# A change to a kernel

A Trainium2 kernel in raw Bass. Each change is traced through the code before it is run; then its result is given, and at the end why.

## The inputs

From the reference program:

~~~python
D_MODEL = 1024
BATCH = 1
SEQ = 256
DEPTH = 2
N_MEM = 256
D_MIX = D_MODEL
HGRN_DK = 128
HGRN_DV = 128
HGRN_WIDTH = D_MIX // 2
HGRN_HEADS = HGRN_WIDTH // HGRN_DV
HGRN_KW = HGRN_HEADS * HGRN_DK
FOX_DH = 64
FOX_WIDTH = D_MIX - HGRN_WIDTH
FOX_HEADS = FOX_WIDTH // FOX_DH
CHUNK = 64
Q_BLOCK = 128
D_FF = 2816
CROSS_HEADS = 4
CROSS_DH = D_MODEL // CROSS_HEADS
EPS = 1e-6
N_IN = 2 * HGRN_KW + 2 * HGRN_WIDTH + 3 * FOX_WIDTH + FOX_HEADS
HEAD_DIM = 64
ROPE_THETA = 500000.0
ROT_DIMS = HEAD_DIM // 4
NORM_EPS = 1e-6
MASK_BIG = 1e30
NSA_HEADS = 8
NSA_KV_GROUPS = 2
NSA_HPG = NSA_HEADS // NSA_KV_GROUPS
CMP_LEN = 32
CMP_STRIDE = 16
CMP_HIDDEN = 2 * HEAD_DIM
SEL_LEN = 64
SEL_TOPN = 16
SEL_LOCAL = 2
WIN_LEN = 512
DIL_HEADS = 8
DIL_PAIRS = ((128, 1), (512, 4), (2048, 16))
MLA_HEADS = 16
MLA_Q_RANK = 256
MLA_KV_RANK = 128
MLA_NOPE = 64
MLA_ROPE = 32
MLA_V = 64
NSA_Q_W = NSA_HEADS * HEAD_DIM
NSA_KV_W = NSA_KV_GROUPS * HEAD_DIM
NSA_GATE_W = 3 * NSA_HEADS
def setup_inputs(seed=0):
    out = dict(first_inputs(seed))
    for name, value in second_inputs(seed + 1).items():
        if name != "x":
            out[name + "_2"] = value
    return out
def setup_inputs(seed=0):
    import zlib
    import numpy as np
    out = dict(_drawn_inputs(seed))
    spreads = {}
    factors = {'cross_norm': 7.37,
     'mem_norm': 4.362,
     'ffn1_norm_2': 4.638,
     'ffn2_norm_2': 5.34,
     'mix_norm_2': 5.552,
     'nsa_cmp_pos_k_2': 8.0,
     'mla_q_norm_2': 8.0,
     'mla_kv_norm_2': 8.0,
     'final_norm_2': 8.08,
     'nsa_cmp_pos_v_2': 2.952}
    for name, (base, spread) in spreads.items():
        noise = np.random.default_rng([zlib.crc32(name.encode()), seed]).standard_normal(out[name].shape)
        drawn = base * np.exp(spread * noise) if base else spread * noise
        out[name] = jnp.asarray(drawn.astype(out[name].dtype))
    for name, factor in factors.items():
        out[name] = (out[name] * factor).astype(out[name].dtype)
    return out
~~~

## The kernel

This version passes the check below. Parts that the changes do not touch are left out, as marked.

~~~python
import numpy as np
import concourse.bass as bass
from concourse import mybir
F32 = mybir.dt.float32
F32R = mybir.dt.float32r
ALU = mybir.AluOpType
ACTF = mybir.ActivationFunctionType
AX = mybir.AxisListType
P = 128
D = 1024
S = 256
NT = S // P
KT = D // P
# ... lines 14 to 34 left out
SLOT = KT * 512
# ... lines 36 to 77 left out
class Signal:
    counting = True
    def __init__(self, nc, name, by=1):
        self.sem, self.by = nc.alloc_semaphore(name), by
        self.value, self.raised = {}, 0
    def __getitem__(self, key):
        return self.sem, self.value.get(key, 0) if Signal.counting else self.value[key]
    def tick(self, key):
        self.raised += self.by
        if Signal.counting:
            assert key not in self.value, key
            self.value[key] = self.raised
        assert self.value[key] == self.raised, key
        return self.sem, self.by
# ... lines 92 to 118 left out
def program(nc, a, c, out):
    def sb(name, shape):
        return nc.alloc_sbuf_tensor(name, shape, F32)
    psum = nc.alloc_psum_tensor("psum", [P, 8, 512], F32)
# ... lines 123 to 134 left out
    ARENA = 26 * 1024 + 256
# ... lines 136 to 142 left out
    arena, arena_r = place("arena", [P, ARENA])
    hT, heads_hi = place("heads_hi", [P, KT, S])
# ... lines 145 to 149 left out
    ring, ring_r = place("ring", [P, 2, SLOT])
    OUT_PARTS = ARENA - 4 * KT // 2 * 512
# ... lines 152 to 157 left out
    signals = []
    def signal(name, by=1):
        signals.append(Signal(nc, name, by))
        return signals[-1]
    x_in, mem_in, setup_in = signal("x_in", 16), signal("mem_in", 16), signal("setup_in", 16)
    mix_in, wide_in, stored = signal("mix_in", 16), signal("wide_in", 16), signal("stored", 16)
    ring_in = [signal(f"ring_in{s}", 16) for s in range(2)]
    gu_in = [signal(f"gu_in{s}", 16) for s in range(2)]
    dn_in = [signal(f"dn_in{s}", 16) for s in range(2)]
    x_new, squared, mean_square, rms, hat_done = (signal(n) for n in ("x_new", "squared", "mean_square", "rms", "hat_done"))
    turned, h_hi, h_lo, h_act, h_dve = (signal(n) for n in ("turned", "h_hi", "h_lo", "h_act", "h_dve"))
    gu_hi, gu_lo, dn_hi, dn_lo = (signal(n) for n in ("gu_hi", "gu_lo", "dn_hi", "dn_lo"))
    gu_done, gu_cross, gu_sum, dn_done = signal("gu_done"), signal("gu_cross"), signal("gu_sum"), signal("dn_done")
    gated, combined, hid_hi_done, hid_lo_done = (signal(n) for n in ("gated", "combined", "hid_hi", "hid_lo"))
    product, product_out = signal("product"), signal("product_out")
    mem_ready, mem_turned, mem_T = signal("mem_ready"), signal("mem_turned"), signal("mem_T")
    setup_pe, setup_act, setup_dve, setup_pool = (signal(f"setup_{n}") for n in ("pe", "act", "dve", "pool"))
    gates_act, gates_dve, keys_done, zeroed, head_rms = (signal(n) for n in ("gates_act", "gates_dve", "keys_done", "zeroed", "head_rms"))
    spread, spread_relu, spread_exp, spread_q, spread_sum = (signal(n) for n in ("spread", "spread_relu", "spread_exp", "spread_q", "spread_sum"))
    picked, diag_sum, diag_done = (signal(n) for n in ("picked", "diag_sum", "diag_done"))
    lin_scored, lin_added, lin_summed, lin_out = (signal(n) for n in ("lin_scored", "lin_added", "lin_summed", "lin_out"))
    oh_act, oh_done, fox_z, fox_u, fox_c = (signal(n) for n in ("oh_act", "oh_done", "fox_z", "fox_u", "fox_c"))
    scored, masked, biased, exped, summed, gate_in, scaled = (signal(n) for n in ("scored", "masked", "biased", "exped", "summed", "gate_in", "scaled"))
    prob_turned, prob_T, weighed = signal("prob_turned"), signal("prob_T"), signal("weighed")
# ... lines 182 to 187 stand in the diff
    even_pe, even_pos, even_gate, even_sig, even_hid = (signal(f"even_{n}") for n in ("pe", "pos", "gate", "sig", "hid"))
    even_kv, even_pc, even_exp = (signal(f"even_{n}") for n in ("kv", "pc", "exp"))
    mla_pe, kr_in = signal("mla_pe"), signal("kr_in")
    latent_sq, latent_mean, latent_rms, latent_hat, latent_act, latent_dve = (signal(f"latent_{n}") for n in ("sq", "mean", "rms", "hat", "act", "dve"))
    turn, cycle, emptied_by = [0], [8], [None] * 8
    def bank(PE, emptied, b=None):
        if b is None:
            b = turn[0] % cycle[0]
            turn[0] += 1
        if emptied_by[b]:
            PE.wait_ge(*emptied_by[b])
        emptied_by[b] = emptied
        return b
    FFN_NORM = (0, 3, 4, 7, 9, 11, 12, 14)
    MIX_NORM = lambda l: 4 * l + 1
    CROSS_NORM = lambda l: 4 * l + 2
    END1, EVEN_NORM, MLA_NORM, END2 = 8, 10, 13, 15
    gain_of = {}
    for l in range(DEPTH):
        for n, g in ((4 * l, 0), (4 * l + 1, 1), (4 * l + 2, 2), (4 * l + 3, 4)):
            gain_of[n] = lambda k, g=g, l=l: gains[:, g, l, k:k + 1]
        for n, g in ((FFN_NORM[4 + 2 * l], 5), ((EVEN_NORM, MLA_NORM)[l], 6), (FFN_NORM[5 + 2 * l], 7)):
            gain_of[n] = lambda k, g=g, l=l: gains[:, g, l, k:k + 1]
    ffn_w = [tuple(a[f"ffn{n}_w_{part}"][l] for part in ("gate", "up", "down")) for l in range(DEPTH) for n in (1, 2)]
# ... lines 212 to 233 left out
    def pe_turn(PE, n, emptied):
        for k0 in range(0, KT, 4):
            PE.wait_ge(*hat_done[n, 0])
            banks = [bank(PE, emptied(k)) for k in range(k0, k0 + 4)]
# ... lines 238 to 243 left out
    turned_at, product_at, misc_at, out_at, heads_at, score_at = {}, {}, {}, {}, {}, {}
    prob_at, mem_at, rot_at, diag_at, lin_at = {}, {}, {}, {}, {}
    def act_parts(ACT, n, hi):
        for k in range(KT):
            ACT.wait_ge(*turned[n, k])
            ACT.activation(hi[:, k, :], psum[:, turned_at[n, k], 0:S], ACTF.Copy,
                           scale=gain_of[n](k)).then_inc(*h_hi.tick((n, k)))
    def dve_parts(DVE, n, hi, lo):
        for k in range(KT):
            DVE.wait_ge(*h_hi[n, k])
            DVE.scalar_tensor_tensor(lo[:, k, :], psum[:, turned_at[n, k], 0:S], gain_of[n](k), hi[:, k, :].bitcast(F32),
                                     ALU.mult, ALU.subtract).then_inc(*h_lo.tick((n, k)))
    def act_plain(ACT, n):
        for k in range(0, KT, 2):
            ACT.wait_ge(*turned[n, k])
            ACT.activation(hT[:, k, :], psum[:, turned_at[n, k], 0:S], ACTF.Copy,
                           scale=gain_of[n](k)).then_inc(*h_act.tick((n, k)))
    def dve_plain(DVE, n):
        for k in range(1, KT, 2):
            DVE.wait_ge(*turned[n, k])
            DVE.tensor_scalar(hT[:, k, :], psum[:, turned_at[n, k], 0:S], gain_of[n](k), None,
# ... lines 265 to 269 left out
    LOADS += [("even", w) for w in ("kv", "w", "c", "qb", "kb", "vb", "wo0", "wo1")]
    LOADS += [("mla", w) for w in ("in", "uq", "wo0", "wo1")]
    slot_of = {name: n % 2 for n, name in enumerate(LOADS)}
    def weights(name, k, n, of=None):
        return (of or ring)[:, slot_of[name], 0:k * n].rearrange("p (k n) -> p k n", k=k)
    def sp_load(SP, name, src, emptied=None):
        if emptied:
            SP.wait_ge(*emptied)
        SP.dma_start(weights(name, src.shape[1], src.shape[2]), src).then_inc(*ring_in[slot_of[name]].tick(name))
    def loaded(name):
        return ring_in[slot_of[name]][name]
    take = carve(arena_r, ARENA)
# ... lines 282 to 321 left out
    def act_gu_hi(ACT, f, b, j):
        s = b % 2
        ACT.wait_ge(*gu_in[s][f, b, 1])
        ACT.activation(gu_hi_t[:, s, j, :], flat(gu_w[:, s, j, :, :]), ACTF.Copy).then_inc(*gu_hi.tick((f, b, j)))
    def dve_gu_lo(DVE, f, b, j):
        s = b % 2
        DVE.wait_ge(*gu_hi[f, b, j])
        DVE.tensor_tensor(gu_lo_t[:, s, j, :], flat(gu_w[:, s, j, :, :]), gu_hi_t[:, s, j, :].bitcast(F32),
                          ALU.subtract).then_inc(*gu_lo.tick((f, b, j)))
    def act_dn_hi(ACT, f, b):
        s = b % 2
        ACT.wait_ge(*dn_in[s][f, b])
        ACT.activation(dn_hi_t[:, s, :], dn_w[:, s, :], ACTF.Copy).then_inc(*dn_hi.tick((f, b)))
    def dve_dn_lo(DVE, f, b):
        s = b % 2
        DVE.wait_ge(*dn_hi[f, b])
        DVE.tensor_tensor(dn_lo_t[:, s, :], dn_w[:, s, :], dn_hi_t[:, s, :].bitcast(F32),
                          ALU.subtract).then_inc(*dn_lo.tick((f, b)))
# ... lines 340 to 349 left out
    def pe_ffn(PE, f):
# ... lines 351 to 353 left out
        for b in range(FB):
            s = b % 2
            for j in range(2):
                g = bank(PE, gu_sum[f, b], GU[s][j])
# ... lines 358 to 372 left out
    def pe_down(PE, f, b):
        s, last = b % 2, b == FB - 1
        if b == 0:
            for i in range(NT):
                for half in range(2):
                    bank(PE, x_new[FFN_NORM[f] + 1, i, half], ACC[2 * i + half])
        PE.wait_ge(*dn_lo[f, b])
        PE.wait_ge(*hid_lo_done[f, b])
        for i in range(NT):
            for p, (l, r) in enumerate(((hid_hi_t, dn_hi_t), (hid_hi_t, dn_lo_t), (hid_lo_t, dn_hi_t))):
# ... lines 383 to 390 left out
    def act_ffn(ACT, f):
# ... lines 392 to 396 left out
        for b in range(FB):
            s = b % 2
            ACT.wait_ge(*gu_done[f, b])
            ACT.activation(cross_t[:, s, :, :], psum[:, GU[s][0]:GU[s][1] + 1, S:2 * S], ACTF.Copy).then_inc(*gu_cross.tick((f, b)))
# ... lines 401 to 405 left out
            ACT.activation(hid_hi_t[:, s, :], hidden[:, s, :], ACTF.Copy).then_inc(*hid_hi_done.tick((f, b)))
# ... lines 407 to 414 left out
    def dve_ffn(DVE, f):
# ... lines 416 to 420 left out
        for b in range(FB):
# ... lines 422 to 430 left out
            DVE.tensor_tensor(hid_lo_t[:, s, :], hidden[:, s, :], hid_hi_t[:, s, :].bitcast(F32),
                              ALU.subtract).then_inc(*hid_lo_done.tick((f, b)))
# ... lines 433 to 445 left out
    def out_hi_part(at, ch):
        if at == MIX_PARTS and ch == 0:
            return flat(hat_r[:, :, :]).rearrange("p (k n) -> p k n", k=kc)
        return arena_r[:, at + ch * kc * 512:at + (ch + 1) * kc * 512].rearrange("p (k n) -> p k n", k=kc)
# ... lines 450 to 454 left out
    def out_chunk(st, ch, of=None):
        return weights(out_load(st, ch // 2), KT, 512, of)[:, (ch % 2) * kc:(ch % 2 + 1) * kc, :]
    def act_out_hi(ACT, st, at, ch):
        ACT.wait_ge(*loaded(out_load(st, ch // 2)))
        ACT.activation(out_hi_part(at, ch), out_chunk(st, ch), ACTF.Copy).then_inc(*out_hi.tick((st, ch)))
    def dve_out_lo(DVE, st, at, ch):
        DVE.wait_ge(*out_hi[st, ch])
        DVE.tensor_tensor(out_chunk(st, ch, ring_r), out_chunk(st, ch), out_hi_part(at, ch).bitcast(F32),
                          ALU.subtract).then_inc(*out_lo.tick((st, ch)))
    def pe_out(PE, st, n, at, ready, *between):
        for m, (i, ch) in enumerate(OUT_ORDER):
# ... lines 466 to 468 left out
            if ch % 2 == 0:
                out_at[st, i, half] = bank(PE, x_new[n, i, half], 2 * half + i)
            PE.wait_ge(*store_lo[st, ready[ch % 2]])
            PE.wait_ge(*out_lo[st, ch])
            for p, (h, w) in enumerate(((head_hi, out_hi_part(at, ch)), (head_hi, out_chunk(st, ch, ring_r)), (head_lo, out_hi_part(at, ch)))):
# ... lines 474 to 478 left out
    def act_out(ACT, n, next_ffn=None):
        for m, (i, ch) in enumerate(OUT_ORDER):
# ... lines 481 to 485 left out
    def dve_out(DVE, st, n, next_ffn=None):
        for m, (i, ch) in enumerate(OUT_ORDER):
# ... lines 488 to 503 left out
    def act_store(ACT, st, k, n, ready, gain=1.0):
        ACT.wait_ge(*ready)
        ACT.activation(head_hi(st, k, n), psum[:, heads_at[st, k], 0:n * S], ACTF.Copy, scale=gain).then_inc(*store_hi.tick((st, k)))
    def dve_store(DVE, st, k, n, gain=1.0):
        DVE.wait_ge(*store_hi[st, k])
        DVE.scalar_tensor_tensor(head_lo(st, k, n), psum[:, heads_at[st, k], 0:n * S], gain, head_hi(st, k, n).bitcast(F32),
                                 ALU.mult, ALU.subtract).then_inc(*store_lo.tick((st, k)))
# ... lines 511 to 515 left out
    def pe_pair_scores(PE, A, s, parts):
        banks = score_at[A, s] = [bank(PE, masked[A, s], s % 2 * 2 + e) for e in range(2)]
        for i, (at, w) in enumerate(SEGS):
# ... lines 519 to 525 left out
    def dve_pair_max(DVE, A, s, room, mask, scale):
# ... lines 527 to 530 left out
        for e in range(2):
            for i, (at, w) in enumerate(SEGS):
# ... lines 533 to 537 left out
    def act_pair_exp(ACT, A, s, room):
        r = s % 3
        ACT.wait_ge(*biased[A, s])
        for e in range(2):
            for i, (at, w) in enumerate(SEGS):
# ... lines 543 to 545 left out
    def dve_pair_diag(DVE, A, s, room, gate=None):
# ... lines 547 to 559 left out
    def pe_pair_turn(PE, A, s, room):
        r = s % 3
        banks = [bank(PE, prob_T[A, s], 4 + e) for e in range(2)]
# ... lines 563 to 568 left out
    def act_pair_T(ACT, A, s, room):
# ... lines 570 to 572 left out
        ACT.activation(room["pT"][:, s % 2], psum[:, 4:6, 0:W_PAIR], ACTF.Copy).then_inc(*prob_T.tick((A, s)))
    def pe_pair_weigh(PE, A, s, room, tile, v, first=True, last=True, more=None, b=6):
        PE.wait_ge(*prob_T[A, s])
        if first:
            heads_at[A, tile] = bank(PE, store_lo[A, tile], b)
# ... lines 578 to 587 left out
    def pe_project_T(PE, key, w, c0, m, src, emptied, norm=None, n_k=KT, b=None):
        b = product_at[key] = bank(PE, emptied, b)
# ... lines 590 to 593 left out
        t.then_inc(*product.tick(key))
    def pe_project_N(PE, key, w, c0, n, i, src, emptied, norm=None, b=None):
        b = product_at[key] = bank(PE, emptied, b)
        for k in range(KT):
            if norm is not None:
                PE.wait_ge(*plain_done(norm, k))
            t = PE.matmul(psum[:, b, 0:n], src[:, k, i * P:(i + 1) * P], w[:, k, c0:c0 + n], start=(k == 0), stop=(k == KT - 1))
        t.then_inc(*product.tick(key))
    def act_product(ACT, key, dst, m, n, fn=ACTF.Copy):
        ACT.wait_ge(*product[key])
        ACT.activation(dst, psum[0:m, product_at[key], 0:n], fn).then_inc(*product_out.tick(key))
    def pe_mem_turn(PE, l):
        PE.wait_ge(*mem_ready["hat"])
        for kt in range(KT):
            b = mem_at[l, kt] = bank(PE, mem_T[l, kt])
# ... lines 609 to 611 left out
    def act_mem_T(ACT, l):
        for kt in range(KT):
            ACT.wait_ge(*mem_turned[l, kt])
            ACT.activation(memT[:, kt, :], psum[:, mem_at[l, kt], 0:S], ACTF.Copy,
                           scale=gains[:, 3, l, kt:kt + 1]).then_inc(*mem_T.tick((l, kt)))
    def pe_mem_k(PE, l, n):
        w = (l, f"wk{n // 4}")
        PE.wait_ge(*mem_T[l, KT - 1])
        PE.wait_ge(*loaded(w))
        pe_project_T(PE, (l, "mk", n), weights(w, KT, 512), (n % 4) * P, P, memT, product_out[l, "mk", n])
    def pe_mem_v(PE, l, n, b=None):
        w = (l, f"wv{n // 2}")
        PE.wait_ge(*loaded(w))
        pe_project_N(PE, (l, "mv", n), weights(w, KT, 512), 0, 512, n % 2, memT, product_out[l, "mv", n], b=b)
# ... lines 626 to 655 left out
    fm_parts, fox_pick = arena_r[0:104, fox_at:fox_at + S], arena_r[0:104, fox_at + S:fox_at + S + 8]
# ... lines 657 to 669 left out
    def sp_hybrid(SP, l):
# ... lines 671 to 677 left out
        sp_load(SP, (l, "q"), part("q"), product[l, "mk", 3])
        sp_load(SP, (l, "hg"), part("hg"), product[l, "z", 3])
        sp_load(SP, (l, "vh"), part("vh"), product[l, "q", 3])
        sp_load(SP, (l, "vf"), part("vf"), product[l, "hg", 1])
        sp_load(SP, (l, "qf"), part("qf"), product[l, "vh", 1])
        sp_load(SP, (l, "kf"), part("kf"), product[l, "vf", 1])
        sp_load(SP, (l, "fg"), part("fg", HEADS_F), product[l, "qf", 3])
        sp_load(SP, (l, "wk1"), half("cross_wk", 1), product[l, "kf", 3])
        sp_load(SP, (l, "wv0"), half("cross_wv", 0), product[l, "fg", 0])
        sp_load(SP, (l, "wo0"), half("w_out", 0), product[l, "mk", 7])
        sp_load(SP, (l, "wo1"), half("w_out", 1), product[l, "mv", 1])
        sp_load(SP, (l, "wv1"), half("cross_wv", 1), out_done[("mix", l), 1, 1])
        sp_load(SP, (l, "wq0"), half("cross_wq", 0), out_done[("mix", l), 3, 1])
        sp_load(SP, (l, "wq1"), half("cross_wq", 1), product[l, "mv", 3])
        sp_load(SP, (l, "co0"), half("cross_wo", 0), product[l, "cq", 3])
        sp_load(SP, (l, "co1"), half("cross_wo", 1), product[l, "cq", 7])
        sp_ffn_start(SP, f + 1, weighed[("cross", l), CROSS_HEADS - 1])
        sp_ffn_split(SP, f + 1, 0)
    def pe_job(PE, l, part, j):
# ... lines 697 to 701 left out
        if j == 0:
            PE.wait_ge(*loaded((l, part)))
        emptied = fox_z[l] if part == "fg" else product_out[l, part, j]
        if part in ("vf", "vh", "hg"):
            pe_project_N(PE, (l, part, j), weights((l, part), KT, 512), 0, 512, j, hT, emptied, n)
        elif part == "fg":
            pe_project_T(PE, (l, part, j), weights((l, part), KT, HEADS_F), 0, HEADS_F, hT, emptied, n)
        else:
            pe_project_T(PE, (l, part, j), weights((l, part), KT, 512), j * P, P, hT, emptied, n)
    def pe_hybrid(PE, l):
# ... lines 712 to 720 left out
        for step in range(len(SPREAD) + 1):
# ... lines 722 to 733 left out
        PE.wait_ge(*product_out[l, "kf", 3])
# ... lines 735 to 739 left out
        for step in range(1, n_pairs + 1):
# ... lines 741 to 753 left out
    def pe_diagonal_sums(PE, l, s):
        r = s % 2
        b = diag_at[l, s] = bank(PE, picked[l, s], 6 + s % 2)
# ... lines 757 to 760 left out
    def pe_linear_scores(PE, l, h):
        b = lin_at[l, h] = bank(PE, lin_added[l, h], 4 + h % 2)
# ... lines 763 to 780 left out
    def pe_linear_sums(PE, l, h, b=None):
        dst, vs = aT[:, h % 2, :], slice(h * P, (h + 1) * P)
        PE.wait_ge(*lin_added[l, h])
        PE.wait_ge(*product_out[l, "vh", 1])
        b = lin_at[l, h, "out"] = bank(PE, lin_out[l, h], b)
# ... lines 786 to 789 left out
    def pe_linear_heads(PE, l):
        st = ("mix", l)
        PE.wait_ge(*oh_done[l, "scaled"])
        for k in range(0, HEADS_H, 2):
            b = heads_at[st, k] = bank(PE, store_lo[st, k], 6 + k // 2)
# ... lines 795 to 798 left out
    def act_job(ACT, l, part, j):
# ... lines 800 to 810 left out
        elif part in ("vf", "vh", "hg"):
            act_product(ACT, (l, part, j), {"vf": vf, "vh": vh, "hg": hg}[part][:, j, :], P, 512, ACTF.Silu if part == "hg" else ACTF.Copy)
        else:
            act_product(ACT, (l, part, j), {"z": hy_z, "q": hy_q, "qf": qf, "kf": kf}[part][:, j, :], P, S,
                        ACTF.Silu if part == "q" else ACTF.Copy)
    def act_hybrid(ACT, l):
# ... lines 817 to 824 left out
        ACT.wait_ge(*product_out[l, "z", 3])
        ACT.activation(flat(hy_u), flat(hy_z), ACTF.Abs).then_inc(*gates_act.tick((l, "abs")))
        ACT.wait_ge(*gates_act[l, "abs"])
        ACT.activation(flat(hy_u), flat(hy_u), ACTF.Exp, scale=-1.0).then_inc(*gates_act.tick((l, "exp")))
# ... lines 829 to 836 left out
        for dst, key in ((q1, "q1"), (q2, "q2")):
            ACT.wait_ge(*gates_dve[l, key])
            ACT.activation(flat(dst), flat(dst), ACTF.Exp).then_inc(*gates_act.tick((l, key)))
        for I in range(1, BL // CH):
# ... lines 841 to 849 left out
        for step in range(len(SPREAD)):
# ... lines 851 to 866 left out
        for step in range(1, n_pairs + 2):
# ... lines 868 to 881 left out
    def act_linear_out(ACT, l, h):
        ACT.wait_ge(*lin_summed[l, h])
        ACT.activation(oh[:, :, h * P:(h + 1) * P], psum[:, lin_at[l, h, "out"], 0:S].rearrange("p (i n) -> p i n", i=NT),
                       ACTF.Copy).then_inc(*lin_out.tick((l, h)))
# ... lines 886 to 888 left out
        ACT.activation(flat(xd), flat(xd), ACTF.Relu, scale=-1.0).then_inc(*spread_relu.tick((l, s)))
        ACT.wait_ge(*spread_relu[l, s])
        ACT.activation(flat(xd), flat(xd), ACTF.Exp, scale=-1.0).then_inc(*spread_exp.tick((l, s)))
    def dve_fox_logit(DVE, l):
        DVE.wait_ge(*product[l, "fg", 0])
        DVE.tensor_scalar(fz, psum[0:HEADS_F, product_at[l, "fg", 0], 0:S], fox_bias[:, l:l + 1], None, ALU.add).then_inc(*fox_z.tick(l))
    def dve_fox_gate(DVE, l):
        DVE.wait_ge(*fox_z[l])
        DVE.wait_ge(*fox_u[l, "ln"])
        DVE.scalar_tensor_tensor(fz, fz, 0.0, fu, ALU.min, ALU.subtract).then_inc(*fox_c.tick((l, "log")))
# ... lines 899 to 910 left out
        for e in range(2):
            t = DVE.scalar_tensor_tensor(fm_parts[e * HD + 32:e * HD + 32 + HEADS_F], fc, -float(DH_F) ** 0.5,
                                         fm_parts[0:HEADS_F].bitcast(F32), ALU.mult, ALU.subtract)
        t.then_inc(*fox_c.tick((l, "lo")))
    def dve_gates(DVE, l):
        oml = bc(lower[:, 1, l, :], HEADS_H, S)
        DVE.wait_ge(*product_out[l, "z", 3])
# ... lines 918 to 927 left out
    def dve_log_forget(DVE, l):
# ... lines 929 to 936 left out
        DVE.tensor_tensor(flat(t1), flat(hy_u), flat(t1), ALU.subtract).then_inc(*gates_dve.tick((l, "f3")))
# ... lines 938 to 943 left out
        DVE.tensor_tensor(flat(q2), flat(q2), flat(q1), ALU.subtract)
        DVE.tensor_tensor(flat(hy_z), flat(hy_z), flat(q1), ALU.subtract).then_inc(*gates_dve.tick((l, "z_ln")))
# ... lines 946 to 955 left out
        DVE.tensor_tensor(t2, g0[:, :, 1:S + 1], hy_z, ALU.subtract).then_inc(*gates_dve.tick((l, "gk")))
    def dve_decayed(DVE, l):
        for dst, n, key in ((q1, CH, "q1"), (q2, BL, "q2")):
            v4 = lambda ap: ap.rearrange("p h (c t) -> p h c t", t=n)
            DVE.tensor_tensor(v4(dst), v4(g0[:, :, 1:S + 1]), bc(g0[:, :, 0:S:n], HEADS_H, S // n, n),
                              ALU.subtract).then_inc(*gates_dve.tick((l, key)))
        gk = g0[:, :, 1:S + 1].rearrange("p h (c s) -> p h c s", s=BL)
        kk = hy_k.rearrange("p h (c s) -> p h c s", s=BL)
        for I in range(1, BL // CH):
            n = CH * I
            DVE.tensor_tensor(k1[:, :, :, I, 0:n], bc(g0[:, :, n:S:BL], HEADS_H, S // BL, n), gk[:, :, :, 0:n],
                              ALU.subtract).then_inc(*gates_dve.tick((l, "k1", I)))
        for cc, at in ((1, 0), (2, 64), (3, 192)):
            n = BL * cc
            t = DVE.tensor_tensor(k2[:, :, at:at + n], bc(g0[:, :, n:n + 1].rearrange("p h o -> p (h o)"), HEADS_H, n),
                                  g0[:, :, 1:n + 1], ALU.subtract)
        t.then_inc(*gates_dve.tick((l, "k2")))
        DVE.wait_ge(*product_out[l, "q", 3])
# ... lines 974 to 976 left out
        for I in range(1, BL // CH):
# ... lines 978 to 983 left out
    def dve_diagonal(DVE, l, s):
# ... lines 985 to 992 left out
        DVE.tensor_tensor(xds[:, s % 2], gq, gk, ALU.subtract).then_inc(*spread.tick((l, s)))
# ... lines 994 to 1013 left out
        for step in range(len(SPREAD) + 1):
# ... lines 1015 to 1052 left out
        for step in range(1, n_pairs + 2):
# ... lines 1054 to 1076 left out
    take = carve(arena, OUT_PARTS)
# ... lines 1078 to 1083 left out
    def cross_piece(l, p, of):
        return weights((l, f"wq{p // 4}"), KT, 512, of)[:, :, (p % 4) * P:(p % 4 + 1) * P]
    def piece_hi(p):
        return piece_room[:, (p + 2) % 3, :].rearrange("p (k n) -> p k n", k=KT)
    def act_piece(ACT, l, p):
        if p < PIECES:
            ACT.wait_ge(*loaded((l, f"wq{p // 4}")))
            if p >= 3:
                ACT.wait_ge(*product[l, "cq", p - 3])
            else:
                ACT.wait_ge(*(turned[CROSS_NORM(l), KT - 1] if p > 0 else squared[CROSS_NORM(l), 1, 1]))
            ACT.activation(piece_hi(p), cross_piece(l, p, ring), ACTF.Copy).then_inc(*cq_hi.tick((l, p)))
    def dve_piece(DVE, l, p):
        if p < PIECES:
            DVE.wait_ge(*cq_hi[l, p])
            DVE.tensor_tensor(cross_piece(l, p, ring_r), cross_piece(l, p, ring), piece_hi(p).bitcast(F32),
                              ALU.subtract).then_inc(*cq_lo.tick((l, p)))
    def pe_cross(PE, l):
# ... lines 1102 to 1120 left out
        pe_out(PE, st, FFN_NORM[2 * l + 1], OUT_PARTS, (2, 6), last_heads, lambda: pe_cross_weigh(PE, l, 3))
    def pe_cross_query(PE, l, p):
        n = CROSS_NORM(l)
        PE.wait_ge(*cq_lo[l, p])
        b = product_at[l, "cq", p] = bank(PE, product_out[l, "cq", p], 6 + p % 2)
        for ps, (w, h) in enumerate(((piece_hi(p), heads_hi), (piece_hi(p), heads_lo), (cross_piece(l, p, ring_r), heads_hi))):
# ... lines 1127 to 1130 left out
        t.then_inc(*product.tick((l, "cq", p)))
    def pe_cross_scores(PE, l, h):
        st = ("cross", l)
        PE.wait_ge(*product_out[l, "cq", 2 * h + 1])
        b = score_at[st, h] = bank(PE, exped[st, h], h)
# ... lines 1136 to 1140 left out
    def pe_cross_turn(PE, l, h):
        st = ("cross", l)
        PE.wait_ge(*scaled[st, h])
        b = prob_at[st, h] = bank(PE, prob_T[st, h], 4 + h % 2)
# ... lines 1145 to 1149 left out
    def pe_cross_weigh(PE, l, h):
        st = ("cross", l)
        PE.wait_ge(*prob_T[st, h])
        b = heads_at[st, 2 * h] = bank(PE, store_lo[st, 2 * h], CROSS_HEADS_AT[h])
# ... lines 1154 to 1166 left out
    def act_cross_T(ACT, l, h):
# ... lines 1168 to 1171 left out
        ACT.activation(cross_pT[:, h % 2, :], psum[:, prob_at[st, h], :], ACTF.Copy).then_inc(*prob_T.tick((st, h)))
    def act_cross(ACT, l):
# ... lines 1174 to 1180 left out
        for p in range(PIECES):
# ... lines 1182 to 1185 left out
            if p == 6:
                act_cross_T(ACT, l, 0)
                act_out_hi(ACT, st, OUT_PARTS, 0)
# ... lines 1189 to 1193 left out
        act_out_hi(ACT, st, OUT_PARTS, 1)
# ... lines 1195 to 1197 left out
        for ch in (2, 3):
            act_out_hi(ACT, st, OUT_PARTS, ch)
# ... lines 1200 to 1216 left out
    def dve_cross(DVE, l):
# ... lines 1218 to 1227 left out
        dve_out_lo(DVE, st, OUT_PARTS, 0)
# ... lines 1229 to 1233 left out
        dve_out_lo(DVE, st, OUT_PARTS, 1)
        dve_store(DVE, st, 4, 2)
        dve_store(DVE, st, 6, 2)
        for ch in (2, 3):
            dve_out_lo(DVE, st, OUT_PARTS, ch)
# ... lines 1239 to 1241 left out
    def act_rotate(ACT, key, rows, ready, room):
        ACT.wait_ge(*ready)
        ACT.activation(room[0:rows, 0, :], psum[0:rows, product_at[key], 0:S], ACTF.Copy).then_inc(*rot_raw.tick(key))
    def pe_rotate(PE, key, rows, room, swap, b=None):
        b = rot_at[key] = bank(PE, rot_part[key], b)
        PE.wait_ge(*rot_raw[key])
        PE.matmul(psum[0:rows, b, 0:S], swap, room[0:rows, 0, :], start=True, stop=True).then_inc(*rot_swapped.tick(key))
    def dve_rotate(DVE, key, rows, room, dst, cos, sin):
        DVE.wait_ge(*rot_raw[key])
        DVE.tensor_tensor(dst, room[0:rows, 0, :], cos, ALU.mult)
        DVE.wait_ge(*rot_swapped[key])
        DVE.tensor_tensor(room[0:rows, 1, :], psum[0:rows, rot_at[key], 0:S], sin, ALU.mult).then_inc(*rot_part.tick(key))
        DVE.wait_ge(*rot_part[key])
        DVE.tensor_tensor(dst, dst, room[0:rows, 1, :], ALU.add).then_inc(*rot_done.tick(key))
    take = carve(arena, OUT_PARTS)
# ... lines 1257 to 1259 left out
    vsw, vb = take(NT, 256), take(NT, 512)
# ... lines 1261 to 1283 left out
    tmp_of = {key: ev_tmp[m % 3] for m, key in enumerate(ROTATED)}
    EV_LATER = [(name, j) for name in ("qb", "kb") for j in range(4)] + [("vb", 0), ("vb", 1)]
    LATER_BANK = 7
    EV_STEPS = [(j, br) for j in range(4) for br in (1, 2)] + [(j, 0) for j in range(4)]
    EV_SCALE = float(HD) ** -0.5
    cmp_w = weights(("even", "c"), 32, P)
    ev_parts = arena_r[:, OUT_PARTS + KT * 512:OUT_PARTS + 2 * KT * 512].rearrange("p (c k n) -> p c k n", c=2, k=KT)
    EV_SPLIT = [("vc", 0), ("ks", 0), ("kw", 0)] + [(name, j) for name in ("qa", "qb", "kb") for j in range(4)]
    EV_COLUMN = {("vc", 0): P, ("ks", 0): 2 * P, ("kw", 0): 0}
    def ev_weight(p, ring_of, arena_of):
        name, j = EV_SPLIT[p]
        c0 = EV_COLUMN.get((name, j), j * P)
        if name == "qa":
            w = arena_of[:, OUT_PARTS:OUT_PARTS + KT * 512].rearrange("p (k n) -> p k n", k=KT)
        else:
            load, n = {"vc": ("kv", 512), "ks": ("kv", 512), "kw": ("w", 280)}.get(name, (name, 512))
            w = weights(("even", load), KT, n, ring_of)
        return w[:, :, c0:c0 + P]
    def ev_loaded(p):
# ... lines 1303 to 1305 left out
        return loaded(("even", {"vc": "kv", "ks": "kv", "kw": "w"}.get(name, name)))
    def ev_key(p):
        return ("even", "vc") if EV_SPLIT[p][0] == "vc" else ("even",) + EV_SPLIT[p]
    def act_ev_piece(ACT, p):
        ACT.wait_ge(*ev_loaded(p))
        if p >= 3:
            ACT.wait_ge(*product[ev_key(p - 3)])
        else:
            ACT.wait_ge(*(turned[EVEN_NORM, KT - 1] if p > 0 else squared[EVEN_NORM, 1, 1]))
        ACT.activation(piece_hi(p), ev_weight(p, ring, arena), ACTF.Copy).then_inc(*ev_hi.tick(p))
    def dve_ev_piece(DVE, p):
        DVE.wait_ge(*ev_hi[p])
        DVE.tensor_tensor(ev_weight(p, ring_r, arena_r), ev_weight(p, ring, arena), piece_hi(p).bitcast(F32),
                          ALU.subtract).then_inc(*ev_lo.tick(p))
    def act_ev_tokens(ACT):
        for k in range(KT):
            ACT.wait_ge(*plain_done(EVEN_NORM, k))
        ACT.activation(ev_parts[:, 0, :, :], hT[:, :, :], ACTF.Copy).then_inc(*ev_hi.tick("tokens"))
    def dve_ev_tokens(DVE):
        DVE.wait_ge(*ev_hi["tokens"])
        DVE.tensor_tensor(ev_parts[:, 1, :, :], hT[:, :, :], ev_parts[:, 0, :, :].bitcast(F32), ALU.subtract).then_inc(*ev_lo.tick("tokens"))
    def ev_passes(p):
        w_hi, w_lo = piece_hi(p), ev_weight(p, ring_r, arena_r)
        return [(w[:, k, :], ev_parts[:, c, k, :], n) for n, (w, c) in enumerate(((w_hi, 0), (w_hi, 1), (w_lo, 0))) for k in range(KT)]
    def pe_ev_split(PE, name, j, emptied, b=None, between=None):
        p = EV_SPLIT.index((name, j))
        key = ev_key(p)
# ... lines 1333 to 1335 left out
        b = product_at[key] = bank(PE, emptied, b)
        passes = ev_passes(p)
        for n, (w, h, _) in enumerate(passes):
# ... lines 1339 to 1341 left out
        t.then_inc(*product.tick(key))
    def sp_even(SP):
# ... lines 1344 to 1351 left out
        for j, name in enumerate(("nsa_cmp_pos_k_2", "nsa_cmp_pos_v_2")):
            for half in range(2):
                SP.dma_start(posr[0:CMP_LEN, j, half * HD:(half + 1) * HD], a[name][0]).then_inc(*mix_in.tick(("even", "pos", j, half)))
        SP.dma_start(arena[:, OUT_PARTS:OUT_PARTS + KT * 512].rearrange("p (k n) -> p k n", k=KT),
                     w_in[:, :, 0:512]).then_inc(*qa_in.tick("even"))
        SP.wait_ge(*product["even", "vs", 1])
        for j, name in enumerate(("k", "v")):
# ... lines 1359 to 1361 left out
        sp_load(SP, ("even", "vb"), w_in[:, :, 2328:2840], product["even", "qb", 3])
        sp_load(SP, ("even", "wo0"), by_rows(a["ev_w_out_2"][0])[:, :, 0:512], product["even", "kb", 3])
        sp_load(SP, ("even", "wo1"), by_rows(a["ev_w_out_2"][0])[:, :, 512:1024], product["even", "vb", 1])
        sp_ffn_start(SP, 5)
        sp_ffn_split(SP, 5, 0)
    def pe_even_qa_compress(PE, j, m):
# ... lines 1368 to 1370 left out
        c = misc_at[name] = bank(PE, even_hid[m])
# ... lines 1372 to 1378 left out
    def pe_even_rotated(PE, name, j, load, c0, last=None):
        key = "even", name, j
        if j == 0:
            PE.wait_ge(*loaded(("even", load[0])))
        pe_project_T(PE, key, weights(("even", load[0]), KT, load[1]), c0, P, hT, rot_raw[key], EVEN_NORM)
        if last:
            pe_rotate(PE, last, P, tmp_of[last[1:]], ev_swap)
    def pe_even(PE):
        n = EVEN_NORM
        pe_turn(PE, n, lambda k: plain_done(n, k))
        kv, wg = weights(("even", "kv"), KT, 512), weights(("even", "w"), KT, 280)
        pe_even_rotated(PE, "kc", 0, ("kv", 512), 0)
        pe_ev_split(PE, "vc", 0, product_out["even", "vc"])
        PE.wait_ge(*mix_in["even", "pos", 1, 1])
        for j in range(2):
            b = misc_at["pos", j] = bank(PE, even_pos[j])
# ... lines 1395 to 1397 left out
        for i in range(NT):
            pe_project_N(PE, ("even", "vs", i), kv, 3 * P, P, i, hT, product_out["even", "vs", i], n)
        pe_ev_split(PE, "kw", 0, rot_raw["even", "kw", 0])
        pe_rotate(PE, ("even", "ks", 0), P, tmp_of["ks", 0], ev_swap)
        for i in range(NT):
            pe_project_N(PE, ("even", "vw", i), wg, P, P + 24, i, hT, even_gate[i], n)
# ... lines 1404 to 1412 left out
        b = misc_at["kcd"] = bank(PE, even_kv["kcd"])
        PE.matmul(psum[0:HD, b, 0:2 * NCMP], w2[:, 0, :], flat(ev_hid[:, 0, :, :]), start=True, stop=True).then_inc(*even_pe.tick("kcd"))
        b = misc_at["vcn"] = bank(PE, even_kv["vcn"])
# ... lines 1416 to 1420 left out
        for odd in range(2):
            b = misc_at["pc", odd] = bank(PE, even_pc["raw", odd])
# ... lines 1423 to 1426 left out
                    t = PE.matmul(psum[:, b, o:o + NCMP], ev_qa[r, j, i * P:(i + 1) * P], kcd[r, j // 2, :], start=True, stop=True,
                                  skip_group_check=True)
            t.then_inc(*even_pe.tick(("pc", odd)))
        pe_even_pair_scores(PE, 0)
        for m in range(2):
            pe_even_later(PE, m)
            pe_even_later_rotate(PE, m)
        PE.wait_ge(*even_pc["gated", 0])
        for h2 in range(4):
            b = misc_at["pcT", h2] = bank(PE, pc_T[h2], 4 + h2 % 2)
            for hh in range(2):
                for i in range(NT):
                    t = PE.transpose(psum[0:NCMP, b, hh * S + i * P:hh * S + (i + 1) * P], pc4[:, i, 2 * h2 + hh, :], ident[:, :])
            t.then_inc(*even_pe.tick(("pcT", h2)))
        n_steps = len(EV_STEPS)
        for step in range(n_steps + 1):
            m = step + 1 if 1 <= step and step + 1 < len(EV_LATER) else None
            if step + 1 < n_steps:
                pe_even_pair_scores(PE, step + 1)
            if m:
                pe_even_later(PE, m)
            if step >= 2:
                pe_even_weigh(PE, step - 2)
            if m:
                pe_even_later_rotate(PE, m)
# ... lines 1452 to 1463 stand in the diff
        name, j = EV_LATER[m]
        if name != "vb":
            pe_rotate(PE, ("even", name, j), P, tmp_of[name, j], ev_swap, LATER_BANK)
    def pe_even_pair_scores(PE, s):
        j, br = EV_STEPS[s]
        if s == 0:
            PE.wait_ge(*doubled["kw", 0])
        if s == 8:
            PE.wait_ge(*rot_done["even", "kb", 3])
        keys = (ksd, kwd)[br - 1][:, j // 2, :] if br else ev_kb[:, j, :]
        pe_pair_scores(PE, "even", s, lambda e: [((ev_qa if br else ev_qb)[e * HD:(e + 1) * HD, j, :], keys[e * HD:(e + 1) * HD, :])])
    def pe_even_weigh(PE, u):
        j, br = EV_STEPS[u]
        if u == 0:
            PE.wait_ge(*product_out["even", "vw", 1])
            PE.wait_ge(*even_kv["vcn"])
            PE.wait_ge(*pc_T[3])
        if u == 8:
            PE.wait_ge(*product_out["even", "vb", 1])
        if br:
            v0 = (br - 1) * P + j // 2 * HD
            pe_pair_weigh(PE, "even", u, even_room, j, lambda e, kt: vsw[:, kt, v0:v0 + HD], br == 1, br == 2,
                          (lambda e: (vcn[0:NCMP, j // 2, :], pcT[0:NCMP, 2 * j + e, :])) if br == 1 else None)
        else:
            pe_pair_weigh(PE, "even", u, even_room, 4 + j, lambda e, kt: vb[:, kt, (2 * j + e) * HD:(2 * j + e + 1) * HD], b=6 + j % 2)
    def act_even_raw(ACT, name, j):
# ... lines 1490 to 1492 left out
        act_rotate(ACT, ("even", name, j), P, product["even", name, j], tmp_of[name, j])
    def act_even(ACT):
# ... lines 1495 to 1511 left out
            act_product(ACT, ("even", "vw", i), vsw[:, i, P:2 * P], P, P)
        for i in range(NT):
            ACT.activation(ev_gates[:, i, :], psum[:, product_at["even", "vw", i], P:P + 24], ACTF.Exp, scale=-1.0).then_inc(*even_gate.tick(i))
        act_even_raw(ACT, "qa", 0)
        act_ev_piece(ACT, 6)
        act_even_raw(ACT, "qa", 1)
        for j, name in enumerate(("ck", "cv")):
            act_even_raw(ACT, "qa", j + 2)
            ACT.wait_ge(*even_pe[name])
            ACT.activation(flat(ev_hid[:, j, :, :]), psum[:, misc_at[name], 0:2 * NCMP], ACTF.Silu).then_inc(*even_hid.tick(j))
        for p in (7, 8):
            act_ev_piece(ACT, p)
        ACT.wait_ge(*even_pc["less", 0])
        ACT.activation(flat(pc), flat(pc), ACTF.Exp).then_inc(*even_exp.tick(0))
        for m in range(2):
            act_ev_piece(ACT, 9 + m)
            act_even_later(ACT, m)
        for h2 in range(4):
            ACT.wait_ge(*even_pe["pcT", h2])
            ACT.activation(flat(pcT[0:NCMP, 2 * h2:2 * h2 + 2, :]), psum[0:NCMP, misc_at["pcT", h2], :], ACTF.Copy).then_inc(*pc_T.tick(h2))
        for step in range(len(EV_STEPS) + 2):
            if step < len(EV_STEPS):
                act_pair_exp(ACT, "even", step, even_room)
            if 1 <= step and step + 1 < len(EV_LATER):
# ... lines 1536 to 1541 stand in the diff
                act_out_hi(ACT, "even", OUT_PARTS, 0)
            if 1 <= step <= len(EV_STEPS):
                act_pair_T(ACT, "even", step - 1, even_room)
            if step == len(EV_STEPS):
                act_out_hi(ACT, "even", OUT_PARTS, 1)
        for ch in (2, 3):
            act_out_hi(ACT, "even", OUT_PARTS, ch)
        act_out(ACT, FFN_NORM[5], 5)
    def act_even_later(ACT, m):
        name, j = EV_LATER[m]
        if name == "vb":
            act_product(ACT, ("even", "vb", j), vb[:, j, :], P, 512)
        else:
            act_even_raw(ACT, name, j)
    def even_tile(u):
        j, br = EV_STEPS[u]
        return j if br else 4 + j
    def dve_even_rotate(DVE, name, j):
        dve_rotate(DVE, ("even", name, j), P, tmp_of[name, j], rot_dst[name, j], ev_cos, ev_sin)
    def dve_doubled(DVE, name, dst, src, ready):
        DVE.wait_ge(*ready)
        for g in range(2):
            for half in range(2):
                t = DVE.tensor_copy(dst[half * HD:(half + 1) * HD, g, :], src[g * HD:(g + 1) * HD, :])
        t.then_inc(*doubled.tick((name, 0)))
# ... lines 1567 to 1577 left out
    def dve_even(DVE):
# ... lines 1579 to 1591 left out
        dve_doubled(DVE, "vc", kvc[:, 1, :, :], ev_raw[:, 1, :], product_out["even", "vc"])
# ... lines 1593 to 1626 left out
        DVE.tensor_tensor(pc, pc, bc(pcs, NT * 8, NCMP), ALU.subtract).then_inc(*even_pc.tick(("less", 0)))
# ... lines 1628 to 1631 left out
        DVE.wait_ge(*even_pc["seen", 0])
        DVE.tensor_reduce(pcs, pc, AX.X, ALU.add).then_inc(*even_pc.tick(("sum", 0)))
        DVE.wait_ge(*even_pc["sum", 0])
        DVE.scalar_tensor_tensor(pci, pcs, 0.0, pcs, ALU.is_equal, ALU.add).then_inc(*even_pc.tick(("safe", 0)))
        DVE.wait_ge(*even_pc["safe", 0])
        DVE.reciprocal(pci, pci).then_inc(*even_pc.tick(("inv", 0)))
        DVE.wait_ge(*even_pc["inv", 0])
        pi3 = pci.rearrange("p (i h) -> p i h", i=NT)
        DVE.tensor_tensor(pi3, pi3, gate_of[:, :, :, 0], ALU.mult).then_inc(*even_pc.tick(("gate", 0)))
        DVE.wait_ge(*even_pc["gate", 0])
        DVE.tensor_tensor(pc, pc, bc(pci, NT * 8, NCMP), ALU.mult).then_inc(*even_pc.tick(("gated", 0)))
        for m in range(2):
            dve_ev_piece(DVE, 9 + m)
            dve_even_rotate(DVE, *EV_LATER[m])
        DVE.tensor_scalar(flat(dilated), flat(dilated), 1.0 / EV_SCALE, None, ALU.mult).then_inc(*even_sig.tick("dilated"))
        DVE.wait_ge(*even_sig["dilated"])
        for step in range(len(EV_STEPS) + 2):
            if step < len(EV_STEPS):
                dve_pair_max(DVE, "even", step, even_room, ev_causal if EV_STEPS[step][1] else dilated, EV_SCALE)
            if 1 <= step <= len(EV_STEPS):
                j, br = EV_STEPS[step - 1]
                dve_pair_diag(DVE, "even", step - 1, even_room,
                              gate_of[:, :, 2 * j:2 * j + 2, br].rearrange("p i e -> p e i") if br else None)
            if 1 <= step and step + 10 < len(EV_SPLIT):
# ... lines 1656 to 1661 stand in the diff
                dve_out_lo(DVE, "even", OUT_PARTS, 0)
            if step == len(EV_STEPS):
                dve_out_lo(DVE, "even", OUT_PARTS, 1)
        for ch in (2, 3):
            dve_out_lo(DVE, "even", OUT_PARTS, ch)
        dve_out(DVE, "even", FFN_NORM[5], 5)
    def pool_even(POOL):
        pool_norm(POOL, FFN_NORM[5])
    take = carve(arena, OUT_PARTS)
    ml_cos, ml_sin, ml_swap = take(S), take(S), take(P)
    ml_mask = take(NT, S)
    ml_tmp = [take(2, S) for _ in range(2)]
    cn = take(NT, 416)
    ch_hat = take(NT, 384)
    cT = take(3, S)
    kr = take(S)
    kr_n = take(NT, 4, MLA_ROPE)
    NQ = 4
    ml_kq = take(NQ, 2, S)
    ml_qr = take(4, S)
    vn = take(NT, D)
    wkv = take(MLA_H * (MLA_NOPE + MLA_V))
    mla_room = pair_room(take)
    ML_SCALE = float(MLA_QK) ** -0.5
# ... lines 1686 to 1688 left out
    def sp_mla(SP):
# ... lines 1690 to 1694 left out
        sp_load(SP, ("mla", "wo0"), w_out[:, :, 0:512], product["mla", "in", 1])
        sp_load(SP, ("mla", "wo1"), w_out[:, :, 512:1024], product["mla", "kq", ML_PAIRS - 1])
        sp_ffn_start(SP, 7)
        sp_ffn_split(SP, 7, 0)
    def pe_mla_rope(PE, g):
        w = weights(("mla", "uq"), 2, MLA_H * MLA_QK)
        b = product_at["mla", "rope", g] = bank(PE, rot_raw["mla", "rope", g], LATER_BANK)
# ... lines 1702 to 1704 left out
        t.then_inc(*product.tick(("mla", "rope", g)))
    def pe_mla_kq(PE, s):
        w = weights(("mla", "uq"), 2, MLA_H * MLA_QK)
        b = product_at["mla", "kq", s] = bank(PE, product_out["mla", "kq", s], LATER_BANK)
# ... lines 1709 to 1711 left out
        t.then_inc(*product.tick(("mla", "kq", s)))
    def pe_mla_v(PE, half):
        for i in range(NT):
            b = product_at["mla", "v", half, i] = bank(PE, product_out["mla", "v", half, i], 2 + 2 * half + i)
            v0 = MLA_H * MLA_NOPE + half * 512
            PE.matmul(psum[:, b, :], cT[:, 2, i * P:(i + 1) * P], wkv[:, v0:v0 + 512], start=True, stop=True).then_inc(*product.tick(("mla", "v", half, i)))
    def pe_mla(PE):
        n = MLA_NORM
        pe_turn(PE, n, lambda k: plain_done(n, k))
        PE.wait_ge(*loaded(("mla", "in")))
        for i in range(NT):
            pe_project_N(PE, ("mla", "in", i), weights(("mla", "in"), KT, 416), 0, 416, i, hT, product_out["mla", "in", i], n)
        banks = [bank(PE, latent_done(k)) for k in range(3)]
        PE.wait_ge(*latent_hat[0])
        for k, b in enumerate(banks):
            PE.transpose(psum[:, b, 0:P], ch_hat[:, 0, k * P:(k + 1) * P], ident[:, :])
        PE.wait_ge(*latent_hat[1])
        for k, b in enumerate(banks):
# ... lines 1730 to 1732 left out
        b = product_at["mla", "kr"] = bank(PE, rot_raw["mla", "kr"])
# ... lines 1734 to 1738 left out
        PE.wait_ge(*loaded(("mla", "uq")))
        PE.wait_ge(*latent_done(2))
        PE.wait_ge(*latent_done(1))
        for step in range(-3, ML_PAIRS + 1):
# ... lines 1743 to 1745 left out
            if 0 <= s < ML_PAIRS:
                PE.wait_ge(*product_out["mla", "kq", s])
# ... lines 1748 to 1760 left out
            if step + 2 < ML_PAIRS and step % 2 == 0:
                pe_rotate(PE, ("mla", "rope", step // 2 + 1), P, ml_tmp[step // 2 % 2], ml_swap, LATER_BANK)
        pe_out(PE, "mla", FFN_NORM[7], OUT_PARTS, (3, 7), lambda: pe_mla_weigh(PE, ML_PAIRS - 1))
    def pe_mla_weigh(PE, s):
        if s == 0:
            PE.wait_ge(*product_out["mla", "v", 1, 1])
        pe_pair_weigh(PE, "mla", s, mla_room, s, lambda e, kt: vn[:, kt, (2 * s + e) * HD:(2 * s + e + 1) * HD])
    def act_mla(ACT):
# ... lines 1769 to 1773 left out
        ACT.wait_ge(*product_out["mla", "in", 1])
# ... lines 1775 to 1778 left out
        for k in (0, 2):
            ACT.wait_ge(*mla_pe["latent", k])
            ACT.activation(cT[:, k, :], psum[:, misc_at["latent", k], 0:S], ACTF.Copy, scale=small[:, 10 + k:11 + k]).then_inc(*latent_act.tick(k))
        act_rotate(ACT, ("mla", "kr"), P, mla_pe["kr"], ml_tmp[0])
        for step in range(-3, ML_PAIRS + 2):
            s = step + 3
            if s < ML_PAIRS and s % 2 == 0:
# ... lines 1786 to 1788 left out
                act_rotate(ACT, ("mla", "rope", g), P, product["mla", "rope", g], ml_tmp[(g + 1) % 2])
# ... lines 1790 to 1798 left out
            if step in (1, 2, ML_PAIRS):
                act_out_hi(ACT, "mla", OUT_PARTS, (1, 2, ML_PAIRS).index(step))
# ... lines 1801 to 1804 left out
        act_out_hi(ACT, "mla", OUT_PARTS, 3)
        act_out(ACT, FFN_NORM[7], 7)
    def dve_mla(DVE):
# ... lines 1808 to 1823 left out
        for step in range(-3, ML_PAIRS + 2):
# ... lines 1825 to 1831 left out
            if step in (1, 2, ML_PAIRS):
                dve_out_lo(DVE, "mla", OUT_PARTS, (1, 2, ML_PAIRS).index(step))
            if step >= 2:
                dve_store(DVE, "mla", step - 2, 1)
        dve_out_lo(DVE, "mla", OUT_PARTS, 3)
# ... lines 1837 to 1841 left out
    sm, gr = ring[:, 0, 0:P], ring[:, 0, P:2 * P]
    memraw = ring[:, 1, 0:NT * D].rearrange("p (i d) -> p i d", i=NT)
    rows_of = lambda ap: ap.rearrange("l (k p) -> (l k) p", p=P)
    e0, e1, mxv = (stat[:, 40 + 4 * j:44 + 4 * j] for j in range(3))
    def sp_setup(SP):
        SP.dma_start(x[:, :, :], a["x"][0].rearrange("(i p) d -> p i d", p=P)).then_inc(*x_in.tick("x"))
        SP.dma_start(ident[:, :], c["ident"]).then_inc(*setup_in.tick("ident"))
        for n, name in enumerate(("ffn1_norm", "mix_norm", "cross_norm", "mem_norm", "ffn2_norm", "ffn1_norm_2", "mix_norm_2", "ffn2_norm_2")):
# ... lines 1850 to 1856 left out
    def pe_setup(PE):
        PE.wait_ge(*setup_in["fox_bias", DEPTH - 1])
        b = misc_at["gains"] = bank(PE, setup_act["gains"])
        PE.transpose(psum[:, b, 0:P], gr, ident[:, :]).then_inc(*setup_pe.tick("gains"))
        b = misc_at["small"] = bank(PE, setup_dve["small"])
        PE.transpose(psum[:, b, 0:13], sm[0:13], ident[0:13, 0:13]).then_inc(*setup_pe.tick("small"))
    def act_setup(ACT):
# ... lines 1864 to 1871 left out
        ACT.activation(gains[:, :, :, :].rearrange("p n l k -> p (n l k)"), psum[:, misc_at["gains"], 0:P],
                       ACTF.Copy).then_inc(*setup_act.tick("gains"))
# ... lines 1874 to 1877 left out
    def dve_setup(DVE):
# ... lines 1879 to 1891 left out
        DVE.tensor_tensor(e0, small[:, 2:6], mxv, ALU.subtract)
        DVE.tensor_tensor(e1, small[:, 6:10], mxv, ALU.subtract).then_inc(*setup_dve.tick("less"))
# ... lines 1894 to 1902 left out
        DVE.tensor_tensor(lower[:, 0, 0, :], e0, e0, ALU.subtract).then_inc(*setup_dve.tick("lb0"))
        DVE.wait_ge(*setup_dve["lb0"])
        DVE.tensor_tensor(lower[:, 0, 1, :], e1, e0, ALU.subtract).then_inc(*setup_dve.tick("lb"))
# ... lines 1906 to 2055 left out
~~~

## The check

Each version is built for the chip and then run in the instruction-level simulator with its race detector on. The run must end, and the outputs must be finite and agree with the reference within bounds. A version can fail by a data race, a semaphore race, a deadlock, NaN or inf, wrong values, a read of memory that it has not written, or a refusal by the build. The simulator fills memory that was never written with NaN and refuses most reads of bytes that still belong to an earlier tile.

## Change 1, to the kernel above

~~~diff
--- before.py
+++ after.py
@@ -182,6 +182,7 @@
     heads_turned, store_hi, store_lo = signal("heads_turned"), signal("store_hi"), signal("store_lo")
     out_hi, out_lo, out_done = (signal(n) for n in ("out_hi", "out_lo", "out_done"))
     cq_hi, cq_lo = signal("cq_hi"), signal("cq_lo")
+    vb_hi, vb_lo = signal("vb_hi"), signal("vb_lo")
     ev_hi, ev_lo, qa_in = signal("ev_hi"), signal("ev_lo"), signal("qa_in", 16)
     rot_raw, rot_swapped, rot_part, rot_done = (signal(n) for n in ("rot_raw", "rot_swapped", "rot_part", "rot_done"))
     doubled, cut, pc_T = signal("doubled"), signal("cut"), signal("pc_T")
@@ -1452,12 +1453,30 @@
             if step >= 1:
                 pe_pair_turn(PE, "even", step - 1, even_room)
         pe_out(PE, "even", FFN_NORM[5], OUT_PARTS, (3, 7), lambda: pe_even_weigh(PE, n_steps - 1))
+    vb_hi_t = arena_r[:, OUT_PARTS:OUT_PARTS + KT * 512].rearrange("p (k n) -> p k n", k=KT)
+    def vb_weight(c, of):
+        return weights(("even", "vb"), KT, 512, of)[:, :, c * P:(c + 1) * P]
+    def act_vb_piece(ACT, c):
+        ACT.wait_ge(*loaded(("even", "vb")))
+        ACT.activation(vb_hi_t[:, :, c * P:(c + 1) * P], vb_weight(c, ring), ACTF.Copy).then_inc(*vb_hi.tick(c))
+    def dve_vb_piece(DVE, c):
+        DVE.wait_ge(*vb_hi[c])
+        DVE.tensor_tensor(vb_weight(c, ring_r), vb_weight(c, ring), vb_hi_t[:, :, c * P:(c + 1) * P].bitcast(F32),
+                          ALU.subtract).then_inc(*vb_lo.tick(c))
+    def pe_vb(PE, j):
+        key = "even", "vb", j
+        PE.wait_ge(*vb_lo[3])
+        b = product_at[key] = bank(PE, product_out[key], LATER_BANK)
+        w_lo = weights(("even", "vb"), KT, 512, ring_r)
+        for m, (c, w) in enumerate(((0, vb_hi_t), (1, vb_hi_t), (0, w_lo))):
+            for k in range(KT):
+                t = PE.matmul(psum[:, b, :], ev_parts[:, c, k, j * P:(j + 1) * P], w[:, k, :], start=(m == 0 and k == 0),
+                              stop=(m == 2 and k == KT - 1))
+        t.then_inc(*product.tick(key))
     def pe_even_later(PE, m):
         name, j = EV_LATER[m]
         if name == "vb":
-            if j == 0:
-                PE.wait_ge(*loaded(("even", "vb")))
-            pe_project_N(PE, ("even", "vb", j), weights(("even", "vb"), KT, 512), 0, 512, j, hT, product_out["even", "vb", j], b=LATER_BANK)
+            pe_vb(PE, j)
         else:
             pe_ev_split(PE, name, j, rot_raw["even", name, j], LATER_BANK)
     def pe_even_later_rotate(PE, m):
@@ -1536,6 +1555,9 @@
                 if step + 10 < len(EV_SPLIT):
                     act_ev_piece(ACT, step + 10)
                 act_even_later(ACT, step + 1)
+            if step in (5, 6):
+                for c in range(2 * step - 10, 2 * step - 8):
+                    act_vb_piece(ACT, c)
             if step >= 2 and EV_STEPS[step - 2][1] != 1:
                 act_store(ACT, "even", even_tile(step - 2), 1, weighed["even", step - 2])
             if step == 8:
@@ -1656,6 +1678,9 @@
                 dve_ev_piece(DVE, step + 10)
             if 1 <= step and step + 1 < len(EV_LATER) and EV_LATER[step + 1][0] != "vb":
                 dve_even_rotate(DVE, *EV_LATER[step + 1])
+            if step in (5, 6):
+                for c in range(2 * step - 10, 2 * step - 8):
+                    dve_vb_piece(DVE, c)
             if step >= 2 and EV_STEPS[step - 2][1] != 1:
                 dve_store(DVE, "even", even_tile(step - 2), 1)
             if step == 8:
~~~

### Trace

1. The hunks in order.
   - Hunk 1 adds the signals `vb_hi` and `vb_lo`, each raised by 1.
   - Hunk 2 adds `vb_hi_t`, which is arena columns OUT_PARTS to OUT_PARTS+4096. It also adds `vb_weight` (ring slot of "vb"), an ACT piece, a DVE piece and `pe_vb` (LATER_BANK = 7). The plain projection from `hT` and its wait on `loaded(("even", "vb"))` go.
   - Hunk 3 makes ACT run vb pieces at steps 5 and 6.
   - Hunk 4 makes DVE run the same pieces at steps 5 and 6.

2. Signals. Both come from `signal(...)`, so they join `signals`. Each piece ticks its key c once. The trips are step 5: range(0, 2), and step 6: range(2, 4), so the keys are 0, 1, 2, 3 and the values 1 to 4. No key repeats, so the assert in `tick` holds. The printed signals add up to about 109 semaphores, plus two. The Trainium skill's overview gives 256 on the core, of which some are reserved, so room is likely not in question.

3. Shapes. KT*512 = 4096, so `vb_hi_t` is [128, 8, 512]. `ev_parts` covers the next 4096 columns as c=2, k=8, which leaves n=256=S. `ev_parts[:, c, k, j*P:(j+1)*P]` is then [128, 128] with tokens in its columns, the stationary side. `w[:, k, :]` is [128, 512], and the output `psum[:, b, :]` is 512 fp32, one bank exactly. The bounds hold at j=1: 128 to 256. All matmul operands are views of `arena_r` or `ring_r`, so the two sides share a dtype.

4. Arithmetic. The passes are (token hi, w hi), (token lo, w hi), (token hi, w lo). `ev_parts[:, 0]` is the rounded `hT` and `[:, 1]` the remainder, as the token functions write them. `start` is set only at m=0, k=0 and `stop` only at m=2, k=7: 24 matmuls, one group. No other group is issued in bank 7 between them, since the loop issues nothing else. The result is the same product as before, up to rounding.

5. Who used the `vb_hi_t` bytes before? They hold the qa weights: DMA (`qa_in`), then the low part in place by DVE, then PE reads for qa 0..3. The new first writer is ACT at step 5. Earlier in its own stream ACT runs `act_even_raw(ACT, "qa", j + 2)` with j=1, whose `act_rotate` waits on `product["even", "qa", 3]`. That increment sits on the last matmul of qa 3. The Trainium skill on TensorE says matmuls complete in program order, so all qa reads are done. DVE's qa writes precede them through `ev_lo`.

6. Who writes these bytes next? `out_hi_part(OUT_PARTS, ch)` has four chunks in 8192 columns, since OUT_PARTS = ARENA - 8192. Chunk 0 covers offsets 0 to 2048, which is k=0..3 of `vb_hi_t`; chunk 1 covers 2048 to 4096; chunks 2 and 3 cover `ev_parts`. Chunk 0 is written by ACT at step 8. Does PE still read `vb_hi_t` then? EV_LATER has qb at 0..3, kb at 4..7, vb at 8 and 9. PE issues vb 1 with m=9 at step 8. At ACT step 8, `act_even_later(ACT, step + 1)` comes first and waits on `product["even", "vb", 1]`. Only then follows `act_out_hi(..., 0)`, so all 24 matmuls of vb 1 have completed. Chunks 1, 2 and 3 come later in the same stream.

7. `ev_parts` now lives two steps longer: its last reader was kb 3 (step 6) and is now vb 1 (step 8). Could a store of the heads land there? Stores run from step 3 on, and the heads must survive beside all four out_hi chunks in `pe_out`, so they cannot occupy this region. The body of `sp_ffn_start` is left out, but SP reaches it only after the "wo1" load, which waits on `product["even", "vb", 1]`.

8. The ring. The even loads alternate kv, w, c, qb, kb, vb, wo0, wo1, so vb shares a slot with qb and wo1, and wo0 shares with kb. The vb DMA waits on `product["even", "qb", 3]`, and PE makes that at step 2. ACT waits on `loaded(("even", "vb"))` before reading. DVE waits on `vb_hi[c]` before its in-place write, so both the DMA and ACT's read of those columns are behind it. Pieces c and c+1 are disjoint 128-column slices. The wo1 DMA waits on product vb 1, which lies behind `vb_lo[3]`, hence behind every ACT and DVE access. The next increment of that slot's semaphore is likewise issued only after ACT's wait was met.

9. PE no longer waits on the load. It waits on `vb_lo[3]`, value 4. DVE is strict FIFO per the Trainium skill, and four unit increments are needed to reach 4, so all low pieces are in. The high pieces are covered because each `vb_lo` increment follows its `vb_hi` wait.

10. Deadlock at steps 5 to 7.
    - PE step 5: scores 6, kb 2, weigh 3, rotate, turn 4.
    - ACT step 5: exp 5, raw kb 2, pieces 0 and 1, then T of 4.
    - DVE step 5: max 5, diag 4, rotate kb 2, pieces 0 and 1.
    - ACT's pieces need only the vb load; DVE's pieces need ACT's, and ACT's preceding printed waits are PE's kb 2 product and DVE's max 5, both earlier.
    - Step 6 repeats with kb 3 and pieces 2 and 3.
    - PE step 7 waits on `rot_done["even", "kb", 3]` for scores 8, then on `vb_lo[3]`. Both come from DVE step 6, which needs nothing from PE step 7.
    - ACT step 7 takes vb 0 and step 8 takes vb 1. No cycle.
    - `act_ev_piece` ends at step 4 (p=14), so the new pieces do not mix with old ones.

11. Bank 7. `bank(PE, product_out[key], LATER_BANK)` first waits on whatever was to empty it. For vb 0 that is `rot_part` of kb 3; for vb 1 it is `product_out` of vb 0. The later `b=6 + j % 2` weigh waits on `product_out` of vb 1. This order is unchanged.

12. Operand rules. ACT reads SBUF fp32 and writes SBUF through the rounding view, and DVE reads two SBUF tensors that both start at partition 0, so the Trainium skill's warning on start quadrants does not apply. The bitcast of `vb_hi_t[:, :, c*P:(c+1)*P]` keeps a 4-byte element, so a column slice does not alter its shape. `vb_hi_t` and `ev_parts` are defined in `program` before any engine body would call them.

13. Weighing. No fault is found. The riskiest new access is the reuse of the out_hi chunk 0 bytes as `vb_hi_t` while PE reads vb 1; the wait on `product[key]` inside `act_product` ahead of `act_out_hi(ACT, "even", OUT_PARTS, 0)` closes it. What remains is the unseen code around the arena. The forecast is that the version passes.

Verdict before the run: it passes the check (chance of passing: 90 in 100).

### Result

The version passed the check. It also gave the right result on a Trainium2 chip.

## Why change 1 passed

A near version failed with a data race:

~~~text
RaceCondition: Single-core race (core 0)
READ(arena_r_50) without proper synchronization with prior op WRITE(arena_r_50) which is Activation instruction #1154, but this READ is only synchronized with Activation instructions through #1153.
Prior Instruction I-15975 : ACT Activation wait:S[ring_in1]>=336 out=[dt.float32r@arena_r_50_set+22784:[[26880, 128], [512, 8], [1, 128]]] in=[dt.float32@ring_63_set+4096:[[8192, 128], [512, 8], [1, 128]], 0, 1, 0] func=ActivationFunctionType.Copy  update:S[vb_hi]++1
[cut]
~~~

From that version to this one:

~~~diff
--- before.py
+++ after.py
@@ -1454,5 +1454,5 @@
                 pe_pair_turn(PE, "even", step - 1, even_room)
         pe_out(PE, "even", FFN_NORM[5], OUT_PARTS, (3, 7), lambda: pe_even_weigh(PE, n_steps - 1))
-    vb_hi_t = arena_r[:, OUT_PARTS + KT * 512:OUT_PARTS + 2 * KT * 512].rearrange("p (k n) -> p k n", k=KT)
+    vb_hi_t = arena_r[:, OUT_PARTS:OUT_PARTS + KT * 512].rearrange("p (k n) -> p k n", k=KT)
     def vb_weight(c, of):
         return weights(("even", "vb"), KT, 512, of)[:, :, c * P:(c + 1) * P]
~~~

The new high parts of the vb weights need 4096 arena columns that nobody else needs from steps 5 to 8. The easiest mistake is to place them on `ev_parts`, which PE still reads for kb 3 and both vb products; its reads for kb 2 are over by then, because ACT's raw copy of kb 2 waits for that product ahead of piece 0. The line that prevents it is `vb_hi_t = arena_r[:, OUT_PARTS:OUT_PARTS + KT * 512]`. OUT_PARTS is 26880 - 8192 = 18688, so the tile covers columns 18688 to 22784 and `ev_parts` covers 22784 to 26880.

The near version added `KT * 512`. Its message shows the Copy that raises `vb_hi` writing at `arena_r` offset 22784, the first column of `ev_parts`. The printed part of the message does not name the reader. It is likely a PE matmul of kb 3: PE's rotation of kb 2 waits for ACT's raw copy of kb 2, the instruction just before piece 0, which fits "only synchronized with Activation instructions through #1153".

The chosen bytes held the qa weights. They are free because ACT has already waited on `product["even", "qa", 3]`. They are needed again by `act_out_hi(ACT, "even", OUT_PARTS, 0)` at step 8, and `act_even_later(ACT, step + 1)` waits there first for the vb 1 product.

The deciding rule, that a write and a read of the same bytes by two different engines need proper synchronization between them, such as a wait, comes from the message; the column ranges come from the code.

The trace in hindsight. The forecast was right. Steps 3, 5 and 6 decided it: the column ranges, the end of the qa reads, and the product wait ahead of out chunk 0. The count of 109 printed signals recounts, as do keys 0 to 3 and vb products at PE steps 7 and 8. Step 10 leaves out the head stores of step 5, which wait on weigh 3 and close no cycle. Step 6 takes a chunk as 2048 columns although the value of `kc` is not printed. Step 7 infers where the heads lie from left-out code. The pass settles those doubts for the simulator, and the chip run gave the right result. The trace placed the two regions side by side but did not say that a shift by 4096 would put ACT's writes on live token parts.

To carry over. When a change borrows scratch columns inside a shared arena, compute the start and end of the new view and of each neighbour. Then find the last read of the old contents and the next write, and the wait that orders each with the new use.
